# Output tail of the hybrid attention layer: post-norm products, row scales, residual adds and final stores redistributed over the engines

A Trainium2 kernel in raw Bass, reviewed for correctness before it was run.

## The reference

~~~python
import math
import jax, jax.numpy as jnp
from jax import lax
import numpy as np
D_MODEL = 1024
BATCH = 1
SEQ = 256
DEPTH = 1
HEAD_DIM = 64
FOX_HEADS = 8
MOBA_HEADS = 8
FOX_WIDTH = FOX_HEADS * HEAD_DIM
MOBA_WIDTH = MOBA_HEADS * HEAD_DIM
MIX_WIDTH = FOX_WIDTH + MOBA_WIDTH
IN_WIDTH = 4 * FOX_WIDTH + FOX_HEADS + 4 * MOBA_WIDTH
FOX_Q_BLOCK = 128
MOBA_BLOCK = 256
MOBA_TOPK = 3
MOBA_Q_CHUNK = 16
RMS_EPS = 1e-6
kernel_name = "hybrid_fox_moba_block"
def rms_norm(x, g):
    xf = x.astype(jnp.float32)
    y = xf * lax.rsqrt(jnp.mean(xf * xf, axis=-1, keepdims=True) + RMS_EPS)
    return (y * g.astype(jnp.float32)).astype(x.dtype)
def alibi_slopes(n_heads):
    return jnp.asarray(2.0 ** (-8.0 * np.arange(1, n_heads + 1) / n_heads), dtype=jnp.float32)
def split_heads(t, n_heads):
    b, s, _ = t.shape
    return t.reshape(b, s, n_heads, HEAD_DIM).transpose(0, 2, 1, 3)
def merge_heads(t):
    b, h, s, d = t.shape
    return t.transpose(0, 2, 1, 3).reshape(b, s, h * d)
def fox_attention(q, k, v, log_f):
    S = q.shape[2]
    F = jnp.cumsum(log_f, axis=-1)
    scale = HEAD_DIM ** -0.5
    outs = []
    for start in range(0, S, FOX_Q_BLOCK):
        end = start + FOX_Q_BLOCK
        qb = q[:, :, start:end]
        kb = k[:, :, :end]
        vb = v[:, :, :end]
        logits = jnp.einsum('bhtd,bhsd->bhts', qb, kb, preferred_element_type=jnp.float32) * scale
        logits = logits + F[:, :, start:end, None] - F[:, :, None, :end]
        t_pos = jnp.arange(start, end)[:, None]
        s_pos = jnp.arange(end)[None, :]
        logits = jnp.where(s_pos <= t_pos, logits, -jnp.inf)
        p = jax.nn.softmax(logits, axis=-1)
        outs.append(jnp.einsum('bhts,bhsd->bhtd', p.astype(v.dtype), vb))
    return jnp.concatenate(outs, axis=2)
def moba_attention(q, k, v, slopes):
    B, H, S, d = q.shape
    nb = -(-S // MOBA_BLOCK)
    pad = nb * MOBA_BLOCK - S
    kp = jnp.pad(k, ((0, 0), (0, 0), (0, pad), (0, 0)))
    vp = jnp.pad(v, ((0, 0), (0, 0), (0, pad), (0, 0)))
    kblk = kp.reshape(B, H, nb, MOBA_BLOCK, d)
    vblk = vp.reshape(B, H, nb, MOBA_BLOCK, d)
    kmean = jnp.mean(kblk.astype(jnp.float32), axis=3)
    n_sel = min(MOBA_TOPK, nb - 1)
    scale = HEAD_DIM ** -0.5
    n_chunks = S // MOBA_Q_CHUNK
    b_idx = jnp.arange(B)[:, None, None, None]
    h_idx = jnp.arange(H)[None, :, None, None]
    blk_ids = jnp.arange(nb)
    in_blk = jnp.arange(MOBA_BLOCK)
    def chunk_fn(c):
        start = c * MOBA_Q_CHUNK
        qc = lax.dynamic_slice_in_dim(q, start, MOBA_Q_CHUNK, axis=2)
        t_pos = start + jnp.arange(MOBA_Q_CHUNK)
        qblk = start // MOBA_BLOCK
        own_start = qblk * MOBA_BLOCK
        k_own = lax.dynamic_slice_in_dim(kp, own_start, MOBA_BLOCK, axis=2)
        v_own = lax.dynamic_slice_in_dim(vp, own_start, MOBA_BLOCK, axis=2)
        s_own = own_start + in_blk
        dist_own = (t_pos[:, None] - s_own[None, :]).astype(jnp.float32)
        lg_own = jnp.einsum('bhqd,bhkd->bhqk', qc, k_own, preferred_element_type=jnp.float32) * scale
        lg_own = lg_own - slopes[:, None, None] * dist_own
        lg_own = jnp.where(s_own[None, :] <= t_pos[:, None], lg_own, -jnp.inf)
        if n_sel == 0:
            p_own = jax.nn.softmax(lg_own, axis=-1)
            return jnp.einsum('bhqk,bhkd->bhqd', p_own.astype(v.dtype), v_own)
        gate = jnp.einsum('bhqd,bhnd->bhqn', qc.astype(jnp.float32), kmean)
        gate = jnp.where(blk_ids < qblk, gate, -jnp.inf)
        _, sel = lax.top_k(gate, n_sel)
        sel_valid = sel < qblk
        k_sel = kblk[b_idx, h_idx, sel]
        v_sel = vblk[b_idx, h_idx, sel]
        s_sel = sel[..., None] * MOBA_BLOCK + in_blk
        dist_sel = (t_pos[None, None, :, None, None] - s_sel).astype(jnp.float32)
        lg_sel = jnp.einsum('bhqd,bhqnkd->bhqnk', qc, k_sel, preferred_element_type=jnp.float32) * scale
        lg_sel = lg_sel - slopes[None, :, None, None, None] * dist_sel
        lg_sel = jnp.where(sel_valid[..., None], lg_sel, -jnp.inf)
        lg_sel = lg_sel.reshape(B, H, MOBA_Q_CHUNK, n_sel * MOBA_BLOCK)
        p = jax.nn.softmax(jnp.concatenate([lg_sel, lg_own], axis=-1), axis=-1).astype(v.dtype)
        p_sel = p[..., :n_sel * MOBA_BLOCK].reshape(B, H, MOBA_Q_CHUNK, n_sel, MOBA_BLOCK)
        p_own = p[..., n_sel * MOBA_BLOCK:]
        return (jnp.einsum('bhqnk,bhqnkd->bhqd', p_sel, v_sel)
                + jnp.einsum('bhqk,bhkd->bhqd', p_own, v_own))
    outs = lax.map(chunk_fn, jnp.arange(n_chunks))
    return outs.transpose(1, 2, 0, 3, 4).reshape(B, H, S, d)
def setup_inputs(seed: int = 0) -> dict:
    key = jax.random.key(seed)
    kx, k1, k2, k3, k4, k5 = jax.random.split(key, 6)
    x = jax.random.normal(kx, (BATCH, SEQ, D_MODEL), jnp.float32)
    norm_pre_g = 1.0 + 0.02 * jax.random.normal(k1, (DEPTH, D_MODEL), jnp.float32)
    w_in = jax.random.normal(k2, (DEPTH, D_MODEL, IN_WIDTH), jnp.float32) * D_MODEL ** -0.5
    fox_forget_b = jax.random.uniform(k3, (DEPTH, FOX_HEADS), jnp.float32, minval=1.0, maxval=5.0)
    w_out = jax.random.normal(k4, (DEPTH, MIX_WIDTH, D_MODEL), jnp.float32) * MIX_WIDTH ** -0.5
    norm_post_g = 1.0 + 0.02 * jax.random.normal(k5, (DEPTH, D_MODEL), jnp.float32)
    return {"x": x, "norm_pre_g": norm_pre_g, "w_in": w_in, "fox_forget_b": fox_forget_b,
            "w_out": w_out, "norm_post_g": norm_post_g}
def reference(x, norm_pre_g, w_in, fox_forget_b, w_out, norm_post_g):
    sizes = [FOX_WIDTH] * 4 + [FOX_HEADS] + [MOBA_WIDTH] * 4
    offsets = [int(o) for o in np.cumsum(sizes)[:-1]]
    slopes = alibi_slopes(MOBA_HEADS)
    for layer in range(DEPTH):
        h = rms_norm(x, norm_pre_g[layer])
        proj = jnp.einsum('bsd,de->bse', h, w_in[layer])
        q_a, k_a, v_a, g_a, f_a, q_b, k_b, v_b, g_b = jnp.split(proj, offsets, axis=-1)
        log_f = jax.nn.log_sigmoid((f_a + fox_forget_b[layer]).astype(jnp.float32))
        y_a = fox_attention(split_heads(q_a, FOX_HEADS), split_heads(k_a, FOX_HEADS),
                            split_heads(v_a, FOX_HEADS), log_f.transpose(0, 2, 1))
        y_a = merge_heads(y_a) * jax.nn.silu(g_a)
        y_b = moba_attention(split_heads(q_b, MOBA_HEADS), split_heads(k_b, MOBA_HEADS),
                             split_heads(v_b, MOBA_HEADS), slopes)
        y_b = merge_heads(y_b) * jax.nn.silu(g_b)
        y = jnp.einsum('bse,ed->bsd', jnp.concatenate([y_a, y_b], axis=-1), w_out[layer])
        x = x + rms_norm(y, norm_post_g[layer])
    return x
_drawn_inputs = setup_inputs
def setup_inputs(seed=0):
    import zlib
    import numpy as np
    out = dict(_drawn_inputs(seed))
    spreads = {}
    factors = {}
    for name, (base, spread) in spreads.items():
        noise = np.random.default_rng([zlib.crc32(name.encode()), seed]).standard_normal(out[name].shape)
        drawn = base * np.exp(spread * noise) if base else spread * noise
        out[name] = __import__('jax').numpy.asarray(drawn.astype(out[name].dtype))
    for name, factor in factors.items():
        out[name] = (out[name] * factor).astype(out[name].dtype)
    return out
~~~

## The kernel before

This version passed the check below.

Parts that the change does not touch are left out, as marked.

~~~python
from contextlib import ExitStack
import concourse.bass as bass
from concourse import mybir
F32 = mybir.dt.float32
F32R = mybir.dt.float32r
ALU = mybir.AluOpType
ACT = mybir.ActivationFunctionType
P = 128
SEQ = 256
D_MODEL = 1024
HEAD_DIM = 64
HEADS = 8
KT = D_MODEL // P
TT = SEQ // P
PAIRS = 2 * HEADS // 2
FOX_PAIRS = HEADS // 2
HALF = D_MODEL // 2
UNIT = 1024
V_UNITS = PAIRS * P * D_MODEL // (P * UNIT)
G_UNITS, QK_UNITS = PAIRS, 2 * PAIRS
UNITS = V_UNITS + G_UNITS + QK_UNITS
QK_0 = V_UNITS + G_UNITS
RING = 4
OUT_OWN = 4
EPS = 1e-6
SCALE = HEAD_DIM ** -0.5
MASKED = -1e32
PARTS = ("hi", "lo")
X_LOADS = 4
WARM_UP = 8
N_CONST = 4
PASSES = ((0, 0), (0, 1), (1, 0))
NB = P + SEQ
def hybrid_layer(nc, xt, x, g_pre, w_units, w_f, f_bias, w_out, g_post, out):
    ctx = ExitStack()
    def sb(name, shape, dt=F32):
        return ctx.enter_context(nc.sbuf_tensor(name, shape, dt))
    def sem(name):
        return ctx.enter_context(nc.semaphore(name))
    with ctx:
# ... lines 41 to 52 left out
        wo = [sb(f"wo_{n}", [P, OUT_OWN, D_MODEL], F32R) for n in PARTS]
        v = sb("v", [P, 2 * TT, D_MODEL], F32R)
        v_pair = sb("v_pair", [P, 2, 2 * TT, P], F32R)
        q_hi = sb("q_hi", [P, 2, SEQ], F32R)
        q_lo = sb("q_lo", [P, 2, SEQ], F32R)
# ... lines 58 to 70 left out
        rrow = sb("rrow", [P, SEQ])
        ms = sb("ms", [P, TT])
        root = sb("root", [P, TT])
        rstd = sb("rstd", [P, TT])
        newton = sb("newton", [P, 2, TT])
        neg_max = sb("neg_max", [P, 4])
        row_sum = sb("row_sum", [P, 4])
        row_inv = sb("row_inv", [P, 4])
        out_sq = sb("out_sq", [P, 5])
        y = xg
        diag = bias[:, 0, 0:SEQ].rearrange("p (t n) -> p t n", t=TT)
        decay = squares
        x_nat = x_t[:, :, :].rearrange("p a b -> p (a b)").rearrange("p (t d) -> p t d", t=TT)
        fz = logits[0:HEADS, :, :].rearrange("p a n -> p (a n)").rearrange("p (a n) -> p a n", n=SEQ)
        ones_row = probs[0:HEADS, 0, 0:SEQ]
        f_neg = probs[0:HEADS, 1, 0:SEQ]
        junk = squares[:, :, :].rearrange("p a b -> p (a b)").rearrange("p (t d) -> p t d", t=TT)
        y_post = h32[:, :, :].rearrange("p a b -> p (a b)").rearrange("p (t d) -> p t d", t=TT)
        decay_dram = nc.dram_tensor("decay_rows_scratch", (HEADS, SEQ), F32, kind="Internal").ap()
        bank = [ctx.enter_context(nc.psum_tensor(f"bank{b}", [P, HALF], F32)) for b in range(8)]
# ... lines 91 to 96 left out
        pv_ps = bank[6][:, :].rearrange("p (a n) -> p a n", a=2)
        out_groups = [(0, slice(0, HALF), bank[7][:, :]), (0, slice(HALF, D_MODEL), bank[0][:, :]),
                      (1, slice(0, HALF), bank[1][:, :]), (1, slice(HALF, HALF + SEQ), bank[2][:, 0:SEQ]),
                      (1, slice(HALF + SEQ, D_MODEL), bank[3][:, 0:SEQ])]
        head_rows = [slice(0, HEAD_DIM), slice(HEAD_DIM, P)]
        s_g_in, s_wf_in, s_fb_in = sem("g_pre_in"), sem("w_f_in"), sem("f_bias_in")
        s_x_in = [sem(f"x_in{c}") for c in range(X_LOADS)]
# ... lines 104 to 111 left out
        s_ohi, s_olo = sem("out_unit_hi"), sem("out_unit_lo")
        s_pool, s_dve = sem("pool_chain"), sem("dve_chain")
        s_ones, s_const = sem("ones"), sem("constants")
        s_xghi, s_xglo = sem("xg_hi"), sem("xg_lo")
        s_table = sem("activation_table")
        s_wfg, s_f = sem("wfg_ready"), sem("f_ready")
        s_sq, s_sqsum, s_ssq = sem("squares_done"), sem("square_sums"), sem("ssq_ready")
        s_ms, s_root, s_rstd = sem("mean_square"), sem("root_ready"), sem("rstd_ready")
        s_diag, s_rbc, s_rrow = sem("diag_ready"), sem("rstd_broadcast"), sem("rrow_ready")
        s_fabs, s_fexp, s_fln = sem("f_abs"), sem("f_exp"), sem("f_ln")
        s_decay, s_decay_st, s_decay_in = sem("decay_rows"), sem("decay_stored"), sem("decay_in")
        s_h32, s_hhi, s_hlo = sem("h32_ready"), sem("h_hi"), sem("h_lo")
        s_vhi, s_vlo = sem("v_hi"), sem("v_lo")
        s_gmul, s_gate = sem("gate_products"), sem("gates_ready")
        s_qhi, s_qlo = sem("q_hi"), sem("q_lo")
        s_khi, s_klo = sem("k_hi"), sem("k_lo")
        s_qk = sem("scores_ready")
        s_bias = sem("bias_ready")
        s_logits = sem("logits_ready")
        s_exp = sem("exp_done")
        s_inv, s_norm = sem("row_inv_ready"), sem("probs_normed")
        s_pt = sem("probs_transposed")
        s_pthi, s_ptlo = sem("pt_hi"), sem("pt_lo")
        s_pv = sem("pv_ready")
        s_y, s_yhi, s_ylo = sem("y_ready"), sem("y_hi"), sem("y_lo")
        s_group = sem("out_group")
        s_osq, s_oms, s_oroot = sem("out_squares"), sem("out_mean_square"), sem("out_root")
        s_ypost, s_yscaled = sem("y_post_ready"), sem("y_post_scaled")
        s_fin = [[sem(f"fin_ready{t}{c}") for c in range(2)] for t in range(TT)]
        s_stored = sem("stored")
        block = ctx.enter_context(nc.Block())
        @block.sync
        def _(sp):
            n = KT // X_LOADS
            sp.dma_start(gpre_col[:, :], g_pre).then_inc(s_g_in, 16)
            for c in range(X_LOADS):
                sp.dma_start(x_t[:, n * c:n * c + n, :], xt[:, n * c:n * c + n, :]).then_inc(s_x_in[c], 16)
                if c == 0:
                    sp.dma_start(wf[:, :, :], w_f).then_inc(s_wf_in, 16)
                    sp.dma_start(raw[:, c, 0:HALF], w_units[c, :, 0:HALF]).then_inc(s_raw_half, 16)
                if c == 0:
                    sp.dma_start(raw[:, c, HALF:], w_units[c, :, HALF:]).then_inc(s_raw_in[c], 16)
                else:
                    sp.dma_start(raw[:, c, :], w_units[c]).then_inc(s_raw_in[c], 16)
            sp.dma_start(fb_col[:, :], f_bias).then_inc(s_fb_in, 16)
            def load_unit(r, s):
                sp.wait_ge(s_lo, r * RING + s + 1 - RING)
                sp.dma_start(raw[:, s, :], w_units[r * RING + s]).then_inc(s_raw_in[s], 16)
            for s in range(RING):
                load_unit(1, s)
            for u in range(V_UNITS, QK_0 + RING):
                load_unit(u // RING, u % RING)
                j = (u - V_UNITS - 3) // 2
                if u % 2 and 0 <= j < OUT_OWN:
                    if j > 1:
                        sp.wait_ge(s_olo, j - 1)
                    sp.dma_start(raw_out[:, j % 2, :], w_out[j]).then_inc(s_raw_out_in[j % 2], 16)
            sp.dma_start(gpost_row[:, :], g_post[0:1, :].to_broadcast((P, D_MODEL))).then_inc(s_gpost_in, 16)
            for s in range(RING):
                load_unit(QK_0 // RING + 1, s)
            sp.wait_ge(s_vlo, 2 * TT)
            for i in range(1, PAIRS + 1):
                if i > 2:
                    sp.wait_ge(s_pv, i - 2)
                sp.dma_start(v_pair[:, (i - 1) % 2, :, :].bitcast(F32),
                             v[:, :, (i - 1) * P:i * P].bitcast(F32)).then_inc(s_vpair_in[(i - 1) % 2], 16)
                for u in range(QK_0 + 6 + 2 * i, QK_0 + 8 + 2 * i):
                    if u < UNITS:
                        load_unit(u // RING, u % RING)
                    elif u < UNITS + RING:
                        sp.wait_ge(s_lo, u + 1 - RING)
                        sp.dma_start(raw[:, u % RING, :], w_out[OUT_OWN + u - UNITS]).then_inc(s_raw_in[u % RING], 16)
            sp.wait_ge(s_h32, KT)
            sp.dma_start(x_nat, x).then_inc(s_xnat_in, 16)
            for t, c in ((0, 0), (0, 1), (1, 0)):
                sp.wait_ge(s_fin[t][c], 1)
                sp.dma_start(out[t, :, c * HALF:(c + 1) * HALF],
                             x_nat[:, t, c * HALF:(c + 1) * HALF]).then_inc(s_stored, 16)
            sp.wait_ge(s_stored, 16 * 2 * TT)
        @block.gpsimd
        def _(pool):
            done = [0]
            def link(ins):
                done[0] += 1
                ins.then_inc(s_pool, 1)
                pool.wait_ge(s_pool, done[0])
            pool.memset(ones[:, :], 1.0).then_inc(s_ones, 1)
            link(pool.memset(ident[:, :], 0.0))
            pool.affine_select(out=ident[:, :], in_=ident[:, :], compare_op=ALU.not_equal, fill=1.0,
                               base=0, pattern=[[-1, P]], channel_multiplier=1).then_inc(s_const, 1)
            for part in k_wide:
                pool.memset(part[:, :, :].bitcast(F32), 0.0).then_inc(s_const, 1)
            pool.memset(ones_row, 1.0).then_inc(s_const, 1)
            pool.memset(causal[:, :], 0.0).then_inc(s_pool, 1)
            pool.iota(dist[:, 0:P], pattern=[[1, P]], base=0, channel_multiplier=-1,
                      allow_small_or_imprecise_dtypes=True).then_inc(s_pool, 1)
            pool.iota(dist[:, P:NB], pattern=[[1, SEQ]], base=-P, channel_multiplier=-1,
                      allow_small_or_imprecise_dtypes=True).then_inc(s_pool, 1)
            for n in range(HEADS):
                pool.memset(slope_col[:, n:n + 1], 2.0 ** (-8.0 * (n + 1) / HEADS) / SCALE).then_inc(s_pool, 1)
            done[0] += 3 + HEADS
            pool.wait_ge(s_pool, done[0])
            for m in (causal, dist):
                for lo, hi, base in ((0, P, 0), (P, NB, P)):
                    pool.affine_select(out=m[:, lo:hi], in_=m[:, lo:hi], compare_op=ALU.is_ge, fill=MASKED,
                                       base=base, pattern=[[-1, hi - lo]], channel_multiplier=1).then_inc(s_pool, 1)
                    done[0] += 1
            n = KT // X_LOADS
            for c in range(1, X_LOADS):
                pool.wait_ge(s_sq, c + 1)
                link(pool.tensor_tensor(squares[:, 0:n, :], squares[:, 0:n, :], squares[:, n * c:n * c + n, :], ALU.add))
            pool.tensor_tensor(squares[:, 0, :], squares[:, 0, :], squares[:, 1, :], ALU.add).then_inc(s_sqsum, 1)
            def fox_bias(i):
                for lo, hi in ((0, P), (P, NB)):
                    last = pool.tensor_tensor(bias[:, :, lo:hi], decay[:, bass.ds(2 * i, 2), 0:hi - lo],
                                              causal[:, lo:hi].unsqueeze(1).to_broadcast((P, 2, hi - lo)), ALU.add)
                    if lo == 0:
                        last.then_inc(s_bias, 1)
# ... lines 230 to 250 left out
            for j in range(OUT_OWN - 1):
                out_unit_low(j)
            pool.wait_ge(s_pool, done[0])
            pool.wait_ge(s_decay_in, 16)
            fox_bias(0)
            out_unit_low(OUT_OWN - 1)
            pool.wait_ge(s_logits, 4)
            norm_probs(0)
            fox_bias(1)
            with pool.Fori(2, FOX_PAIRS) as i:
                norm_probs(i - 1)
                pool.wait_ge(s_logits, 4 * i)
                fox_bias(i)
                y_low(i - 2)
            with pool.Fori(FOX_PAIRS, PAIRS) as i:
                norm_probs(i - 1)
                pool.wait_ge(s_logits, 4 * i)
                moba_bias(i)
                y_low(i - 2)
            norm_probs(PAIRS - 1)
            y_low(PAIRS - 2)
            y_low(PAIRS - 1)
            pool.wait_ge(s_xnat_in, 16)
            pool.wait_ge(s_ypost, 2)
            pool.wait_ge(s_rstd, 2)
            pool.tensor_tensor(y_post[:, 0, HALF:], y_post[:, 0, HALF:], rstd[:, 0:1].to_broadcast((P, HALF)),
                               ALU.mult).then_inc(s_yscaled, 1)
            pool.wait_ge(s_yscaled, 1)
            pool.tensor_tensor(x_nat[:, 0, HALF:], x_nat[:, 0, HALF:], y_post[:, 0, HALF:], ALU.add).then_inc(s_fin[0][1], 1)
        @block.scalar
        def _(act):
            def unit_high(s, n, used=None):
                act.wait_ge(s_raw_in[s], n)
                if used is not None:
                    act.wait_ge(s_used, used)
                nc.scalar.activation(w[0][:, s, :], raw[:, s, :], ACT.Copy).then_inc(s_hi, 1)
            def out_unit_high(j):
                act.wait_ge(s_raw_out_in[j % 2], 16 * (j // 2 + 1))
                nc.scalar.activation(wo[0][:, j, :], raw_out[:, j % 2, :], ACT.Copy).then_inc(s_ohi, 1)
            act.wait_ge(s_ones, 1)
            nc.scalar.activation(root[:, 0:1], ones[:, 0:1], ACT.Copy).then_inc(s_table, 1)
            act.wait_ge(s_g_in, 16)
            n = KT // X_LOADS
            def square(c):
                nc.scalar.activation(squares[:, n * c:n * c + n, :], x_t[:, n * c:n * c + n, :],
                                     ACT.Square).then_inc(s_sq, 1)
            for c in range(X_LOADS):
                act.wait_ge(s_x_in[c], 16)
                for j in range(n * c, n * c + n):
                    nc.scalar.activation(xg[0][:, j, :], x_t[:, j, :], ACT.Copy,
                                         scale=gpre_col[:, j:j + 1]).then_inc(s_xghi, 1)
                if c == 0:
                    act.wait_ge(s_raw_half, 16)
                    nc.scalar.activation(w[0][:, 0, 0:HALF], raw[:, 0, 0:HALF], ACT.Copy).then_inc(s_half_hi, 1)
                    act.wait_ge(s_raw_in[0], 16)
                    nc.scalar.activation(w[0][:, 0, HALF:], raw[:, 0, HALF:], ACT.Copy).then_inc(s_hi, 1)
                else:
                    unit_high(c, 16)
                    square(c - 1)
# ... lines 310 to 316 left out
            def value_high(c):
                act.wait_ge(s_used, 4 * c + 4)
                act.wait_ge(s_rstd, 1)
                for t in range(TT):
                    nc.scalar.activation(v[:, t, c * HALF:(c + 1) * HALF], v_banks[c][t][:, :], ACT.Copy,
                                         scale=rstd[:, t:t + 1]).then_inc(s_vhi, 1)
            unit_high(3, 32, 4)
            value_high(0)
            unit_high(0, 48, 5)
            act.wait_ge(s_fabs, 1)
            nc.scalar.activation(fz[:, 1, :], fz[:, 1, :], ACT.Exp, scale=-1.0).then_inc(s_fexp, 1)
            act.wait_ge(s_fexp, 1)
            nc.scalar.activation(fz[:, 2, :], fz[:, 1, :], ACT.Ln, bias=1.0).then_inc(s_fln, 1)
            unit_high(1, 48, 6)
            value_high(1)
            def gate_round(r):
                for s in range(RING):
# ... lines 334 to 337 left out
                    if r > V_UNITS // RING and s % 2 == 0:
                        part = slice(s // 2 * KT // 2, (s // 2 + 1) * KT // 2)
                        act.wait_ge(s_h32, (s // 2 + 1) * KT // 2)
                        nc.scalar.activation(h[0][:, part, :], h32[:, part, :], ACT.Copy).then_inc(s_hhi, 1)
                    if s % 2:
                        out_unit_high(r * 2 - V_UNITS // 2 + s // 2)
# ... lines 344 to 347 left out
            def probs_high(i):
                act.wait_ge(s_pt, i + 1)
                nc.scalar.activation(p_t0[0][:, :, :], pt0_ps, ACT.Copy).then_inc(s_pthi, 1)
                nc.scalar.activation(p_t1[0][:, :, :], pt1_ps, ACT.Copy).then_inc(s_pthi, 1)
            def exps(i):
                for a in range(2):
                    act.wait_ge(s_logits, 4 * i + 2 * a + 2)
                    for t, (lo, hi) in enumerate(((0, P), (P, NB))):
                        c = 2 * a + t
                        nc.scalar.activation(probs[:, a, lo:hi], logits[:, a, lo:hi], ACT.Exp,
                                             bias=neg_max[:, c:c + 1], scale=-1.0,
                                             accum_out=row_sum[:, c:c + 1]).then_inc(s_exp, 1)
            def y_high(i):
                act.wait_ge(s_y, 2 * i + 2)
                nc.scalar.activation(y[0][:, bass.ds(i, 1), :], y32[:, :].unsqueeze(1), ACT.Copy).then_inc(s_yhi, 1)
            def query_high(i, b):
                act.wait_ge(s_used, QK_0 + 1 + 2 * i)
                nc.scalar.activation(q_hi[:, b, :], bank[0][:, 0:SEQ], ACT.Copy).then_inc(s_qhi, 1)
            def key_high(i):
                act.wait_ge(s_used, QK_0 + 2 + 2 * i)
                for a, own in enumerate(head_rows):
                    nc.scalar.activation(k_wide[0][own, a, :], bank[1][own, 0:SEQ], ACT.Copy).then_inc(s_khi, 1)
            def gates_silu():
                act.wait_ge(s_gmul, PAIRS)
# ... lines 372 to 383 left out
                if first != 1:
                    exps(i - 1)
                if first == 2:
                    unit_high((2 * b + 3) % RING, n, 2 * i + QK_0)
                key_high(i)
            act.wait_ge(s_const, N_CONST)
            attend(0, 0, 16 * (QK_0 // RING + 1), first=1)
            attend(1, 1, 16 * (QK_0 // RING + 2), first=2)
            attend(2, 0, 16 * (QK_0 // RING + 2), fresh=True)
            attend(3, 1, 16 * (QK_0 // RING + 3))
            with act.Fori(2, PAIRS // 2) as it:
                for b in range(2):
                    attend(2 * it + b, b, 16 * (it + QK_0 // RING + 1 + b))
            unit_high(2, 16 * (UNITS // RING + 1), UNITS - 1)
            y_high(PAIRS - 3)
            probs_high(PAIRS - 2)
            unit_high(3, 16 * (UNITS // RING + 1), UNITS)
            exps(PAIRS - 1)
            y_high(PAIRS - 2)
            probs_high(PAIRS - 1)
            y_high(PAIRS - 1)
            nc.scalar.activation(junk[:, 0, 0:1], rstd[:, 0:1], ACT.Sqrt).then_inc(s_table, 1)
            act.wait_ge(s_table, 2)
            for n, (t, cols, group) in enumerate(out_groups):
                act.wait_ge(s_group, n + 1)
                nc.scalar.activation(junk[:, t, cols], group, ACT.Square, accum_out=out_sq[:, n:n + 1]).then_inc(s_osq, 1)
                if cols.stop == D_MODEL:
                    act.wait_ge(s_oms, t + 1)
                    nc.scalar.activation(root[:, t:t + 1], ms[:, t:t + 1], ACT.Sqrt).then_inc(s_oroot, 1)
            act.wait_ge(s_fin[TT - 1][1], 1)
            act.dma_start(out[TT - 1, :, HALF:], x_nat[:, TT - 1, HALF:]).then_inc(s_stored, 16)
        @block.vector
        def _(dve):
            done = [0]
            def link(ins):
                done[0] += 1
                ins.then_inc(s_dve, 1)
                dve.wait_ge(s_dve, done[0])
            def unit_low(s, count):
                dve.wait_ge(s_hi, count)
                nc.vector.tensor_tensor(w[1][:, s, :], raw[:, s, :], w[0][:, s, :].bitcast(F32),
                                        ALU.subtract).then_inc(s_lo, 1)
            dve.wait_ge(s_g_in, 16)
            dve.wait_ge(s_wf_in, 16)
            nc.vector.tensor_tensor(wf[:, :, :], wf[:, :, :],
                                    gpre_col[:, :].unsqueeze(2).to_broadcast((P, KT, HEADS)), ALU.mult).then_inc(s_wfg, 1)
            for j in range(KT):
                if j == KT // X_LOADS:
                    dve.wait_ge(s_half_hi, 1)
                    nc.vector.tensor_tensor(w[1][:, 0, 0:HALF], raw[:, 0, 0:HALF], w[0][:, 0, 0:HALF].bitcast(F32),
                                            ALU.subtract).then_inc(s_half_lo, 1)
                    dve.wait_ge(s_hi, 1)
                    nc.vector.tensor_tensor(w[1][:, 0, HALF:], raw[:, 0, HALF:], w[0][:, 0, HALF:].bitcast(F32),
                                            ALU.subtract).then_inc(s_lo, 1)
                elif j and j % (KT // X_LOADS) == 0:
                    unit_low(j // (KT // X_LOADS) - 1, j // (KT // X_LOADS))
                dve.wait_ge(s_xghi, j + 1)
                nc.vector.scalar_tensor_tensor(out=xg[1][:, j, :], in0=x_t[:, j, :], scalar=gpre_col[:, j:j + 1],
                                               in1=xg[0][:, j, :].bitcast(F32), op0=ALU.mult,
                                               op1=ALU.subtract).then_inc(s_xglo, 1)
            for u in range(X_LOADS - 1, 7):
                unit_low(u % RING, u + 1)
            dve.wait_ge(s_ssq, 1)
            nc.vector.tensor_scalar(ms[:, :], ssq_ps[:, 0:TT], 1.0 / D_MODEL, EPS, ALU.mult, ALU.add).then_inc(s_ms, 1)
            dve.wait_ge(s_root, 1)
            inv, step = newton[:, 0, :], newton[:, 1, :]
            link(nc.vector.reciprocal(inv, root[:, :]))
            link(nc.vector.tensor_tensor(step, inv, inv, ALU.mult))
            link(nc.vector.tensor_tensor(step, step, ms[:, :], ALU.mult))
            link(nc.vector.tensor_scalar(step, step, -0.5, 1.5, ALU.mult, ALU.add))
            nc.vector.tensor_tensor(rstd[:, :], inv, step, ALU.mult).then_inc(s_rstd, 1)
            dve.wait_ge(s_rstd, 1)
            dve.wait_ge(s_const, N_CONST)
            for t in range(TT):
                nc.vector.tensor_scalar(diag[:, t, :], ident[:, :], rstd[:, t:t + 1], None, ALU.mult).then_inc(s_diag, 1)
            unit_low(3, 8)
            def value_low(c):
                for t in range(TT):
                    dve.wait_ge(s_vhi, 2 * c + t + 1)
                    cols = slice(c * HALF, (c + 1) * HALF)
                    nc.vector.scalar_tensor_tensor(out=v[:, TT + t, cols], in0=v_banks[c][t][:, :],
                                                   scalar=rstd[:, t:t + 1], in1=v[:, t, cols].bitcast(F32),
                                                   op0=ALU.mult, op1=ALU.subtract).then_inc(s_vlo, 1)
            dve.wait_ge(s_rbc, 1)
# ... lines 468 to 471 left out
            link(nc.vector.tensor_tensor(fz[:, 0, :], f_ps[0:HEADS, 0:SEQ], rrow[0:HEADS, :], ALU.mult))
            link(nc.vector.tensor_scalar(fz[:, 0, :], fz[:, 0, :], fb_col[:, :], None, ALU.add))
            link(nc.vector.tensor_scalar(fz[:, 1, :], fz[:, 0, :], -1.0, None, ALU.mult))
            nc.vector.tensor_tensor(fz[:, 1, :], fz[:, 1, :], fz[:, 0, :], ALU.max).then_inc(s_fabs, 1)
# ... lines 476 to 480 left out
            link(nc.vector.scalar_tensor_tensor(out=fz[:, 1, :], in0=fz[:, 2, :], scalar=1.0 / SCALE, in1=f_neg,
                                                op0=ALU.mult, op1=ALU.subtract))
            nc.vector.tensor_tensor_scan(fz[:, 0, :], ones_row, fz[:, 1, :], 0.0, ALU.mult, ALU.add).then_inc(s_decay, 1)
            value_low(1)
            def gate_round(r):
                for s in range(RING):
# ... lines 487 to 496 left out
                    if r > V_UNITS // RING and s % 2 == 0:
                        dve.wait_ge(s_hhi, s // 2 + 1)
                        part = slice(s // 2 * KT // 2, (s // 2 + 1) * KT // 2)
                        nc.vector.tensor_tensor(h[1][:, part, :], h32[:, part, :], h[0][:, part, :].bitcast(F32),
                                                ALU.subtract).then_inc(s_hlo, 1)
# ... lines 502 to 513 left out
            def row_logits(i, a):
                for t, (lo, hi, ps) in enumerate(((0, P, s0_ps), (P, NB, s1_ps))):
                    c = 2 * a + t
                    nc.vector.tensor_tensor_reduce(out=logits[:, a, lo:hi], in0=ps[:, a, :], in1=bias[:, a, lo:hi],
                                                   scale=-SCALE, scalar=3.0e38, op0=ALU.add, op1=ALU.min,
                                                   accum_out=neg_max[:, c:c + 1]).then_inc(s_logits, 1)
            def row_inverses(i):
# ... lines 521 to 531 left out
            def gated(i):
                dve.wait_ge(s_pv, i + 1)
                for a in range(2):
                    rows = slice(a * HEAD_DIM, (a + 1) * HEAD_DIM)
                    nc.vector.tensor_tensor(y32[rows, :].unsqueeze(1), pv_ps[rows, a:a + 1, :],
                                            gate[rows, bass.ds(i, 1), :], ALU.mult).then_inc(s_y, 1)
# ... lines 538 to 554 left out
                    unit_low((2 * b + 3) % RING, QK_0 + 4 + 2 * i)
                key_low(i)
                if first == 0:
                    if not (isinstance(i, int) and i == 2):
                        dve.wait_ge(s_ylo, i - 2)
                    gated(i - 2)
            attend(0, 0, first=1)
            attend(1, 1, first=2)
            dve.wait_ge(s_gate, 1)
            attend(2, 0)
            attend(3, 1)
            with dve.Fori(2, PAIRS // 2) as it:
                for b in range(2):
                    attend(2 * it + b, b)
            unit_low(2, UNITS + 3)
            probs_low(PAIRS - 2, PAIRS - 1)
            row_logits(PAIRS - 1, 0)
            row_logits(PAIRS - 1, 1)
            unit_low(3, UNITS + 4)
            row_inverses(PAIRS - 1)
            dve.wait_ge(s_ylo, PAIRS - 2)
            gated(PAIRS - 2)
            probs_low(PAIRS - 1)
            dve.wait_ge(s_ylo, PAIRS - 1)
            gated(PAIRS - 1)
            dve.wait_ge(s_gpost_in, 16)
            dve.wait_ge(s_xnat_in, 16)
            def times_g(n):
                t, cols, group = out_groups[n]
                dve.wait_ge(s_osq, n + 1)
                nc.vector.tensor_tensor(y_post[:, t, cols], group, gpost_row[:, cols], ALU.mult).then_inc(s_ypost, 1)
            def out_rstd(t, groups):
                r, a, m = newton[:, 0, t:t + 1], newton[:, 1, t:t + 1], ms[:, t:t + 1]
                for n in groups:
                    dve.wait_ge(s_osq, n + 1)
                    if n == groups[0]:
                        ins = nc.vector.tensor_scalar(m, out_sq[:, n:n + 1], 1.0 / D_MODEL, EPS, ALU.mult, ALU.add)
                    else:
                        ins = nc.vector.scalar_tensor_tensor(out=m, in0=out_sq[:, n:n + 1], scalar=1.0 / D_MODEL,
                                                             in1=m, op0=ALU.mult, op1=ALU.add)
                    if n != groups[-1]:
                        link(ins)
                ins.then_inc(s_oms, 1)
                times_g(groups[-1])
                dve.wait_ge(s_oms, t + 1)
                link(nc.vector.tensor_scalar(a, m, -0.5, None, ALU.mult))
                dve.wait_ge(s_oroot, t + 1)
                link(nc.vector.reciprocal(r, root[:, t:t + 1]))
                link(nc.vector.scalar_tensor_tensor(out=a, in0=r, scalar=a, in1=r, op0=ALU.mult, op1=ALU.mult))
                nc.vector.scalar_tensor_tensor(out=rstd[:, t:t + 1], in0=a, scalar=1.5, in1=r, op0=ALU.add,
                                               op1=ALU.mult).then_inc(s_rstd, 1)
                dve.wait_ge(s_rstd, t + 2)
            def residual(t, c, groups):
                dve.wait_ge(s_ypost, groups)
                cols = slice(c * HALF, (c + 1) * HALF)
                nc.vector.scalar_tensor_tensor(out=x_nat[:, t, cols], in0=y_post[:, t, cols], scalar=rstd[:, t:t + 1],
                                               in1=x_nat[:, t, cols], op0=ALU.mult, op1=ALU.add).then_inc(s_fin[t][c], 1)
            times_g(0)
            out_rstd(0, (0, 1))
            times_g(2)
            residual(0, 0, 1)
            times_g(3)
            out_rstd(1, (2, 3, 4))
            residual(1, 0, 3)
            residual(1, 1, 5)
        @block.tensor
        def _(pe):
            def products(dst, stationary, moving, count):
                n = 0
                for j in range(count):
                    for a, b in PASSES:
                        n += 1
                        last = nc.tensor.matmul(dst, stationary(a, j), moving(b, j), start=n == 1,
                                                stop=n == count * len(PASSES))
                return last
            def value_half(u, n):
                c, m = divmod(u, V_UNITS // 2)
                j = 2 * m + n
                if u == 0 and n == 0:
                    pe.wait_ge(s_half_lo, 1)
                else:
                    pe.wait_ge(s_lo, u + 1)
                if c == 0:
                    pe.wait_ge(s_xglo, j + 1)
                for a, b in PASSES:
                    for t in range(TT):
                        last = nc.tensor.matmul(v_banks[c][t][:, :], xg[a][:, j, t * P:(t + 1) * P],
                                                w[b][:, u % RING, n * HALF:(n + 1) * HALF],
                                                start=j == 0 and (a, b) == PASSES[0],
                                                stop=j == KT - 1 and (a, b) == PASSES[-1])
                return last
            def value_unit(u):
                value_half(u, 0)
                value_half(u, 1).then_inc(s_used, 1)
# ... lines 649 to 666 left out
            pe.wait_ge(s_sqsum, 1)
            for t in range(TT):
                last = nc.tensor.matmul(ssq_ps[:, t:t + 1], squares[:, 0, t * P:(t + 1) * P], ones[:, 0:1],
                                        start=True, stop=True)
            last.then_inc(s_ssq, 1)
            for u in range(4, 6):
                value_unit(u)
            pe.wait_ge(s_diag, TT)
            for t in range(TT):
                last = nc.tensor.matmul(rrow_ps[:, t * P:(t + 1) * P], ones[:, :], diag[:, t, :], start=True, stop=True)
            last.then_inc(s_rbc, 1)
# ... lines 678 to 695 left out
            def scores(i, b):
# ... lines 697 to 699 left out
                pe.wait_ge(s_klo, 2 * i + 2)
                for dst, rows, keys in ((s0_ps, slice(0, P), P), (s1_ps, slice(P, SEQ), SEQ)):
                    nc.tensor.matmul(dst, q_hi[:, b, rows], k_wide[0][:, :, 0:keys], start=True, stop=False)
                    nc.tensor.matmul(dst, q_hi[:, b, rows], k_wide[1][:, :, 0:keys], start=False, stop=False)
# ... lines 704 to 712 left out
            def values(i, b, loads):
# ... lines 714 to 716 left out
                for n, (t, (x, z)) in enumerate(order):
                    dst = pv_ps if t == 0 else pv_ps[:, :, P:SEQ]
                    last = nc.tensor.matmul(dst, v_pair[:, b, x * TT + t, :], (p_t0, p_t1)[t][z][:, :, :],
                                            start=n == 0, stop=n == len(order) - 1)
                last.then_inc(s_pv, 1)
            def query(i, b):
# ... lines 723 to 753 left out
            def out_part(g, pairs):
                t, cols, dst = out_groups[g]
                for p in pairs:
                    for a, b in PASSES:
                        wide = wo[b][:, p, cols] if p < OUT_OWN else w[b][:, p - OUT_OWN, cols]
                        last = nc.tensor.matmul(dst, y[a][:, p, t * P:(t + 1) * P], wide,
                                                start=p == 0 and (a, b) == PASSES[0],
# ... lines 761 to 786 left out
            for g, first in enumerate((6, 6, 4, 4, 4)):
                out_part(g, range(first, PAIRS)).then_inc(s_group, 1)
def kernel(**inputs):
    import numpy as np
# ... lines 791 to 797 left out
    starts = np.cumsum([0] + widths)
    cols = {n: w_in[:, s:s + width] for n, s, width in zip(names, starts, widths)}
    def tiles(m):
        return m.reshape(KT, P, m.shape[1]).transpose(1, 0, 2)
    units = [tiles(m)[:, 2 * n:2 * n + 2].reshape(P, UNIT) for m in (cols["va"], cols["vb"]) for n in range(KT // 2)]
    def pair_unit(kind, p):
        m = cols[kind + ("a" if p < FOX_PAIRS else "b")]
        c = (p % FOX_PAIRS) * P
        return tiles(m[:, c:c + P]).reshape(P, UNIT)
# ... lines 807 to 809 left out
    arrays = {
        "xt": tiles(x.T),
        "x": x.reshape(TT, P, D_MODEL).transpose(1, 0, 2),
        "g_pre": np.asarray(inputs["norm_pre_g"])[0].reshape(KT, P).T,
        "w_units": np.stack(units),
        "w_f": tiles(cols["fa"]),
        "f_bias": np.asarray(inputs["fox_forget_b"])[0].reshape(HEADS, 1),
        "w_out": np.asarray(inputs["w_out"])[0].reshape(PAIRS, P, D_MODEL),
# ... lines 818 to 821 left out
    aps = {n: nc.dram_tensor("in_" + n, a.shape, mybir.dt.from_np(a.dtype), kind="ExternalInput").ap()
           for n, a in arrays.items()}
    aps["out"] = nc.dram_tensor("out_0", (TT, P, D_MODEL), F32, kind="ExternalOutput").ap()
# ... lines 825 to 828 left out
~~~

## The change

The change shortens the end of the kernel, after the output projection. The last 256 columns of the second token tile are scaled by ScalarE and added to the residual by GpSimd, while VectorE handles the other columns. The products with the post-norm gain are issued between the steps of the mean-square sum, and in the second tile they start as soon as their PSUM group is complete. The last store is split in two, so that SP and ACT each send one part.

~~~diff
--- before.py
+++ after.py
@@ -137,8 +137,9 @@
         s_group = sem("out_group")
         s_osq, s_oms, s_oroot = sem("out_squares"), sem("out_mean_square"), sem("out_root")
         s_ypost, s_yscaled = sem("y_post_ready"), sem("y_post_scaled")
         s_fin = [[sem(f"fin_ready{t}{c}") for c in range(2)] for t in range(TT)]
+        s_last = sem("fin_last_columns")
         s_stored = sem("stored")
         block = ctx.enter_context(nc.Block())
         @block.sync
         def _(sp):
@@ -186,9 +187,11 @@
             for t, c in ((0, 0), (0, 1), (1, 0)):
                 sp.wait_ge(s_fin[t][c], 1)
                 sp.dma_start(out[t, :, c * HALF:(c + 1) * HALF],
                              x_nat[:, t, c * HALF:(c + 1) * HALF]).then_inc(s_stored, 16)
-            sp.wait_ge(s_stored, 16 * 2 * TT)
+            sp.wait_ge(s_last, 1)
+            sp.dma_start(out[1, :, HALF + SEQ:], x_nat[:, 1, HALF + SEQ:]).then_inc(s_stored, 16)
+            sp.wait_ge(s_stored, 16 * (2 * TT + 1))
         @block.gpsimd
         def _(pool):
             done = [0]
             def link(ins):
@@ -276,8 +279,11 @@
             pool.tensor_tensor(y_post[:, 0, HALF:], y_post[:, 0, HALF:], rstd[:, 0:1].to_broadcast((P, HALF)),
                                ALU.mult).then_inc(s_yscaled, 1)
             pool.wait_ge(s_yscaled, 1)
             pool.tensor_tensor(x_nat[:, 0, HALF:], x_nat[:, 0, HALF:], y_post[:, 0, HALF:], ALU.add).then_inc(s_fin[0][1], 1)
+            pool.wait_ge(s_yscaled, 2)
+            pool.tensor_tensor(x_nat[:, 1, HALF + SEQ:], x_nat[:, 1, HALF + SEQ:], y_post[:, 1, HALF + SEQ:],
+                               ALU.add).then_inc(s_last, 1)
         @block.scalar
         def _(act):
             def unit_high(s, n, used=None):
                 act.wait_ge(s_raw_in[s], n)
@@ -409,10 +415,14 @@
                 nc.scalar.activation(junk[:, t, cols], group, ACT.Square, accum_out=out_sq[:, n:n + 1]).then_inc(s_osq, 1)
                 if cols.stop == D_MODEL:
                     act.wait_ge(s_oms, t + 1)
                     nc.scalar.activation(root[:, t:t + 1], ms[:, t:t + 1], ACT.Sqrt).then_inc(s_oroot, 1)
-            act.wait_ge(s_fin[TT - 1][1], 1)
-            act.dma_start(out[TT - 1, :, HALF:], x_nat[:, TT - 1, HALF:]).then_inc(s_stored, 16)
+            act.wait_ge(s_ypost, len(out_groups))
+            act.wait_ge(s_rstd, TT + 1)
+            nc.scalar.activation(y_post[:, 1, HALF + SEQ:], y_post[:, 1, HALF + SEQ:], ACT.Copy,
+                                 scale=rstd[:, 1:2]).then_inc(s_yscaled, 1)
+            act.wait_ge(s_fin[1][1], 1)
+            act.dma_start(out[1, :, HALF:HALF + SEQ], x_nat[:, 1, HALF:HALF + SEQ]).then_inc(s_stored, 16)
         @block.vector
         def _(dve):
             done = [0]
             def link(ins):
@@ -580,9 +590,9 @@
             dve.wait_ge(s_gpost_in, 16)
             dve.wait_ge(s_xnat_in, 16)
             def times_g(n):
                 t, cols, group = out_groups[n]
-                dve.wait_ge(s_osq, n + 1)
+                dve.wait_ge(s_osq if t == 0 else s_group, n + 1)
                 nc.vector.tensor_tensor(y_post[:, t, cols], group, gpost_row[:, cols], ALU.mult).then_inc(s_ypost, 1)
             def out_rstd(t, groups):
                 r, a, m = newton[:, 0, t:t + 1], newton[:, 1, t:t + 1], ms[:, t:t + 1]
                 for n in groups:
@@ -593,10 +603,10 @@
                         ins = nc.vector.scalar_tensor_tensor(out=m, in0=out_sq[:, n:n + 1], scalar=1.0 / D_MODEL,
                                                              in1=m, op0=ALU.mult, op1=ALU.add)
                     if n != groups[-1]:
                         link(ins)
+                        times_g(n + 1)
                 ins.then_inc(s_oms, 1)
-                times_g(groups[-1])
                 dve.wait_ge(s_oms, t + 1)
                 link(nc.vector.tensor_scalar(a, m, -0.5, None, ALU.mult))
                 dve.wait_ge(s_oroot, t + 1)
                 link(nc.vector.reciprocal(r, root[:, t:t + 1]))
@@ -605,19 +615,18 @@
                                                op1=ALU.mult).then_inc(s_rstd, 1)
                 dve.wait_ge(s_rstd, t + 2)
             def residual(t, c, groups):
                 dve.wait_ge(s_ypost, groups)
-                cols = slice(c * HALF, (c + 1) * HALF)
+                cols = slice(0, HALF) if c == 0 else slice(HALF, HALF + SEQ)
                 nc.vector.scalar_tensor_tensor(out=x_nat[:, t, cols], in0=y_post[:, t, cols], scalar=rstd[:, t:t + 1],
                                                in1=x_nat[:, t, cols], op0=ALU.mult, op1=ALU.add).then_inc(s_fin[t][c], 1)
             times_g(0)
             out_rstd(0, (0, 1))
+            residual(0, 0, 1)
             times_g(2)
-            residual(0, 0, 1)
-            times_g(3)
             out_rstd(1, (2, 3, 4))
             residual(1, 0, 3)
-            residual(1, 1, 5)
+            residual(1, 1, 4)
         @block.tensor
         def _(pe):
             def products(dst, stationary, moving, count):
                 n = 0
~~~

## The check

The check is the build for the chip, then a run in the instruction-level simulator with its race detector on. The run must end, and the outputs must be finite and agree with the reference within bounds. The ways it can end:

A. it passes
B. a data race: two accesses to the same memory (SBUF, PSUM or DRAM) that nothing orders, a PSUM bank conflict among them
C. a semaphore race: a wait that different increments can meet, or an increment or clear that is not ordered with a wait and can change what the wait sees
D. deadlock or hang: instructions wait on each other for ever, whether the build finds the cycle, the simulator stops, or the run times out
E. NaN or inf turns up in an output or on the way
F. wrong values: finite, but they differ from the reference by more than the check allows
G. a read of memory that was never written or still holds another tile's data, or an access out of bounds
H. the build refuses the kernel: no space, an operand or instruction that the hardware rules do not allow, or a check of the builder such as low-precision accumulation
I. the chip stops the program with an error

## The review, before the run

**`s_yscaled`, the place that deserves the least trust.**
- Before the change it had one producer, GpSimd. Now ACT increments it too: `nc.scalar.activation(y_post[:, 1, HALF + SEQ:], ...).then_inc(s_yscaled, 1)`.
- GpSimd still executes `pool.wait_ge(s_yscaled, 1)` between scaling `y_post[:, 0, HALF:]` and adding it into `x_nat[:, 0, HALF:]`. That wait must mean "the GpSimd multiply has finished".
- ACT's increment needs `s_ypost` at 5 and `s_rstd` at 3, both produced by VectorE. In the tail, VectorE waits on `s_gpost_in`, `s_xnat_in`, `s_osq`, `s_group`, `s_oms`, `s_oroot`, `s_ypost`, `s_rstd` and its own chain. None of these comes from the GpSimd multiply.
- The multiply's result goes only to the GpSimd add, then through `s_fin[0][1]` to SP. Nothing orders ACT's increment after GpSimd's increment or after the wait for 1.
- If GpSimd is late, ACT brings the count to 1. The wait then passes while the multiply is still in flight, and the add may read unscaled data.
- Expected timing hides this. The 512-column GpSimd multiply takes a little over 1 µs, while VectorE still has one residual, three products and a Newton chain to run. A detector that judges by order rather than by time still sees a threshold that either increment can meet.
- `pool.wait_ge(s_yscaled, 2)` is sound, because it needs both increments.

**PSUM reads in the second tile.**
- `dve.wait_ge(s_osq if t == 0 else s_group, n + 1)` lets VectorE read bank 1, 2 or 3 while ACT squares the same group.
- Both are ordered after the PE writes by `s_group`, so no value can change.
- The Trainium skill's PSUM page says that two engines reading one bank and quadrant at once collide on the chip. A detector that counts read against read would report this earlier in the run. One that requires a write would not.

**Counts.**
- Products run in order 0, 1, 2, 3, 4, so `s_ypost` reaches 5. `residual(0, 0, 1)`, `residual(1, 0, 3)` and `residual(1, 1, 4)` need groups 0, 2 and 3, and GpSimd's wait for 2 needs group 1. All match.
- `s_rstd` reaches 1 early, then 2 and 3. ACT's `TT + 1` is 3.
- `s_stored` receives three SP stores, the new SP store and one ACT store. That makes 80, which equals `16 * (2 * TT + 1)`, and this wait needs every increment.
- `s_last` has one increment and one wait.

**Deadlock.** ACT squares groups 0 and 1 before waiting for `s_oms` 1, and VectorE needs only `s_osq` 2 for that. For the second tile, ACT's fifth square needs only PE, and VectorE's final sum follows it. ACT's scaling precedes its wait for `s_fin[1][1]`, which VectorE reaches without ACT's scaling. No cycle appears.

**Buffers.**
- `y_post[:, 1, 768:]` is written by VectorE, scaled by ACT after `s_ypost` 5, and read by GpSimd after `s_yscaled` 2.
- VectorE's last residual now stops at column 768, so it no longer touches the columns GpSimd adds.
- The two halves stored from `x_nat[:, 1, HALF:]` are disjoint and cover it.
- `out_rstd` still calls `link(ins)` before the next step reads `m`. The interleaved products touch neither `m` nor `newton`.

**Shapes and numerics.** The ACT scale is a `[P, 1]` fp32 operand, and the new operands are all 256 columns in SBUF. Nothing is read unwritten. The new path is a multiply then an add in fp32, the same arithmetic as the existing GpSimd path.

Chances: A 0.15, B 0.14, C 0.66, D 0.01, E 0.005, F 0.015, G 0.005, H 0.01, I 0.005.

Forecast: C

## The result

The version failed with a data race.

~~~text
PsumBankConflict: PSUM bank conflict (core 0): Activation READ(bank1) and the earlier DVE READ(bank1) both use PSUM bank 1, partitions 0-31, and nothing orders them: the earlier instruction is DVE instruction #222 and engine Activation is only synchronized with DVE instructions through #216. Two engines may not access one 2048-byte PSUM bank within the same 32-partition quadrant at the same time, reads included and whether or not their bytes overlap (here partitions 0-127 on DVE and 0-127 on Activation): the bank is one single-ported RAM per partition and the hardware does not arbitrate. On trn2 the NEFF runs to completion and NRT reports TRAINIUM_NC_ERROR_TYPE_PSUM_COLLISION (NRT_EXEC_COMPLETED_WITH_ERR, code 1004), a colliding read can return corrupted data and a colliding Activation or DVE write is mostly dropped; measured for every pairing of a PE write, an Activation read or write and a DVE read or write in one block, clean across quadrants and across banks. Order the two with a semaphore wait, or put them on different banks. (neuron-cc's scheduler fences such pairs, in a pass concourse does not run; Tile serializes the accesses to each PSUM bank.)
Prior Instruction I-1047 : DVE TensorTensor wait:S[out_group]>=3 out=[dt.float32@h32_set+1024:[[2048, 128], [1, 512]]] in=[dt.float32@bank1_set:[[512, 128], [1, 512]], dt.float32@gpost_row_set:[[1024, 128], [1, 512]]] op=AluOpType.mult  update:S[y_post_ready]++1
Current Instruction I-644 : ACT Activation wait:S[out_group]>=3 out=[dt.float32@squares_set+1024:[[2048, 128], [1, 512]], dt.float32@out_sq_set+2:[[5, 128], [1, 1]]] in=[dt.float32@bank1_set:[[512, 128], [1, 512]], 0, 1, 0] func=ActivationFunctionType.Square  update:S[out_squares]++1
~~~

## The repair

A later version passed the same check. Against the failing version:

~~~diff
--- before.py
+++ after.py
@@ -132,19 +132,19 @@
         s_inv, s_norm = sem("row_inv_ready"), sem("probs_normed")
         s_pt = sem("probs_transposed")
         s_pthi, s_ptlo = sem("pt_hi"), sem("pt_lo")
         s_pv = sem("pv_ready")
         s_y, s_yhi, s_ylo = sem("y_ready"), sem("y_hi"), sem("y_lo")
         s_group = sem("out_group")
         s_osq, s_oms, s_oroot = sem("out_squares"), sem("out_mean_square"), sem("out_root")
         s_ypost, s_yscaled = sem("y_post_ready"), sem("y_post_scaled")
         s_fin = [[sem(f"fin_ready{t}{c}") for c in range(2)] for t in range(TT)]
-        s_last = sem("fin_last_columns")
+        s_yscaled_last, s_last = sem("last_columns_scaled"), sem("fin_last_columns")
         s_stored = sem("stored")
         block = ctx.enter_context(nc.Block())
         @block.sync
         def _(sp):
             n = KT // X_LOADS
             sp.dma_start(gpre_col[:, :], g_pre).then_inc(s_g_in, 16)
             for c in range(X_LOADS):
                 sp.dma_start(x_t[:, n * c:n * c + n, :], xt[:, n * c:n * c + n, :]).then_inc(s_x_in[c], 16)
                 if c == 0:
@@ -274,19 +274,19 @@
             y_low(PAIRS - 2)
             y_low(PAIRS - 1)
             pool.wait_ge(s_xnat_in, 16)
             pool.wait_ge(s_ypost, 2)
             pool.wait_ge(s_rstd, 2)
             pool.tensor_tensor(y_post[:, 0, HALF:], y_post[:, 0, HALF:], rstd[:, 0:1].to_broadcast((P, HALF)),
                                ALU.mult).then_inc(s_yscaled, 1)
             pool.wait_ge(s_yscaled, 1)
             pool.tensor_tensor(x_nat[:, 0, HALF:], x_nat[:, 0, HALF:], y_post[:, 0, HALF:], ALU.add).then_inc(s_fin[0][1], 1)
-            pool.wait_ge(s_yscaled, 2)
+            pool.wait_ge(s_yscaled_last, 1)
             pool.tensor_tensor(x_nat[:, 1, HALF + SEQ:], x_nat[:, 1, HALF + SEQ:], y_post[:, 1, HALF + SEQ:],
                                ALU.add).then_inc(s_last, 1)
         @block.scalar
         def _(act):
             def unit_high(s, n, used=None):
                 act.wait_ge(s_raw_in[s], n)
                 if used is not None:
                     act.wait_ge(s_used, used)
                 nc.scalar.activation(w[0][:, s, :], raw[:, s, :], ACT.Copy).then_inc(s_hi, 1)
@@ -413,19 +413,19 @@
             for n, (t, cols, group) in enumerate(out_groups):
                 act.wait_ge(s_group, n + 1)
                 nc.scalar.activation(junk[:, t, cols], group, ACT.Square, accum_out=out_sq[:, n:n + 1]).then_inc(s_osq, 1)
                 if cols.stop == D_MODEL:
                     act.wait_ge(s_oms, t + 1)
                     nc.scalar.activation(root[:, t:t + 1], ms[:, t:t + 1], ACT.Sqrt).then_inc(s_oroot, 1)
             act.wait_ge(s_ypost, len(out_groups))
             act.wait_ge(s_rstd, TT + 1)
             nc.scalar.activation(y_post[:, 1, HALF + SEQ:], y_post[:, 1, HALF + SEQ:], ACT.Copy,
-                                 scale=rstd[:, 1:2]).then_inc(s_yscaled, 1)
+                                 scale=rstd[:, 1:2]).then_inc(s_yscaled_last, 1)
             act.wait_ge(s_fin[1][1], 1)
             act.dma_start(out[1, :, HALF:HALF + SEQ], x_nat[:, 1, HALF:HALF + SEQ]).then_inc(s_stored, 16)
         @block.vector
         def _(dve):
             done = [0]
             def link(ins):
                 done[0] += 1
                 ins.then_inc(s_dve, 1)
                 dve.wait_ge(s_dve, done[0])
@@ -585,50 +585,53 @@
             dve.wait_ge(s_ylo, PAIRS - 2)
             gated(PAIRS - 2)
             probs_low(PAIRS - 1)
             dve.wait_ge(s_ylo, PAIRS - 1)
             gated(PAIRS - 1)
             dve.wait_ge(s_gpost_in, 16)
             dve.wait_ge(s_xnat_in, 16)
             def times_g(n):
                 t, cols, group = out_groups[n]
-                dve.wait_ge(s_osq if t == 0 else s_group, n + 1)
-                nc.vector.tensor_tensor(y_post[:, t, cols], group, gpost_row[:, cols], ALU.mult).then_inc(s_ypost, 1)
+                dve.wait_ge(s_osq, n + 1)
+                kept = group if n == 3 else y_post[:, t, cols]
+                nc.vector.tensor_tensor(kept, group, gpost_row[:, cols], ALU.mult).then_inc(s_ypost, 1)
             def out_rstd(t, groups):
                 r, a, m = newton[:, 0, t:t + 1], newton[:, 1, t:t + 1], ms[:, t:t + 1]
                 for n in groups:
                     dve.wait_ge(s_osq, n + 1)
                     if n == groups[0]:
                         ins = nc.vector.tensor_scalar(m, out_sq[:, n:n + 1], 1.0 / D_MODEL, EPS, ALU.mult, ALU.add)
                     else:
                         ins = nc.vector.scalar_tensor_tensor(out=m, in0=out_sq[:, n:n + 1], scalar=1.0 / D_MODEL,
                                                              in1=m, op0=ALU.mult, op1=ALU.add)
                     if n != groups[-1]:
                         link(ins)
-                        times_g(n + 1)
                 ins.then_inc(s_oms, 1)
+                times_g(groups[-1])
                 dve.wait_ge(s_oms, t + 1)
                 link(nc.vector.tensor_scalar(a, m, -0.5, None, ALU.mult))
                 dve.wait_ge(s_oroot, t + 1)
                 link(nc.vector.reciprocal(r, root[:, t:t + 1]))
                 link(nc.vector.scalar_tensor_tensor(out=a, in0=r, scalar=a, in1=r, op0=ALU.mult, op1=ALU.mult))
                 nc.vector.scalar_tensor_tensor(out=rstd[:, t:t + 1], in0=a, scalar=1.5, in1=r, op0=ALU.add,
                                                op1=ALU.mult).then_inc(s_rstd, 1)
                 dve.wait_ge(s_rstd, t + 2)
             def residual(t, c, groups):
                 dve.wait_ge(s_ypost, groups)
-                cols = slice(0, HALF) if c == 0 else slice(HALF, HALF + SEQ)
-                nc.vector.scalar_tensor_tensor(out=x_nat[:, t, cols], in0=y_post[:, t, cols], scalar=rstd[:, t:t + 1],
+                cols = out_groups[groups - 1][1]
+                kept = out_groups[3][2] if groups == 4 else y_post[:, t, cols]
+                nc.vector.scalar_tensor_tensor(out=x_nat[:, t, cols], in0=kept, scalar=rstd[:, t:t + 1],
                                                in1=x_nat[:, t, cols], op0=ALU.mult, op1=ALU.add).then_inc(s_fin[t][c], 1)
             times_g(0)
             out_rstd(0, (0, 1))
+            times_g(2)
             residual(0, 0, 1)
-            times_g(2)
+            times_g(3)
             out_rstd(1, (2, 3, 4))
             residual(1, 0, 3)
             residual(1, 1, 4)
         @block.tensor
         def _(pe):
             def products(dst, stationary, moving, count):
                 n = 0
                 for j in range(count):
                     for a, b in PASSES:
~~~

## Which parts matter

Each of these was run through the same check:

- the repair without its part at lines 607 to 609 (from `times_g(n + 1)`) of the failing version: passed the check
- only the part of the repair at lines 594 to 595 (from `dve.wait_ge(s_osq if t == 0 else s_group, n + 1)`) of the failing version: failed with a semaphore race ("SemaphoreRace: Activation (I-653) increments semaphore 178:y_post_scaled from 1 to 2 and is not ordered after Pool (I-310)'s wait for it >= 1, which can be met by Pool (I-308) (incremented it to 1) and also by this update: on hardware the wait may pass after either.")
- the repair without its part at lines 283 to 283 (from `pool.wait_ge(s_yscaled, 2)`) of the failing version: deadlocked ("DeadlockException: Deadlock detected! / simulate(): machine quiescent with 6 timeline(s) still parked — deadlock: /   core 0 I-159: parked on SemWait { wait: SyncWait { sync_type: semaphore, id: 184, ant_name: Some("fin_last_columns"), wait_mode: sem_ge_imm, wait_value: Some(1), wait_reg: None }, receive_overhead_ns: 0 }")
- the repair without its part at lines 422 to 422 (from `scale=rstd[:, 1:2]).then_inc(s_yscaled, 1)`) of the failing version: failed with a semaphore race ("SemaphoreRace: Activation (I-653) increments semaphore 178:y_post_scaled from 1 to 2 and is not ordered after Pool (I-310)'s wait for it >= 1, which can be met by Pool (I-308) (incremented it to 1) and also by this update: on hardware the wait may pass after either.")
- the repair without its part at lines 619 to 625 (from `cols = slice(0, HALF) if c == 0 else slice(HALF, HALF + SEQ)`) of the failing version: deadlocked ("DeadlockException: Deadlock detected! / simulate(): machine quiescent with 6 timeline(s) still parked — deadlock: /   core 0 I-159: parked on SemWait { wait: SyncWait { sync_type: semaphore, id: 184, ant_name: Some("fin_last_columns"), wait_mode: sem_ge_imm, wait_value: Some(1), wait_reg: None }, receive_overhead_ns: 0 }")
- only the part of the repair at lines 141 to 141 (from `s_last = sem("fin_last_columns")`) of the failing version: failed with a data race, as before

## Why

**The fault.** The change replaces the wait in `times_g` by `dve.wait_ge(s_osq if t == 0 else s_group, n + 1)`. For the second token tile, VectorE's product no longer waits for ScalarE's square of the same group, but for the PE's matmuls.

ScalarE waits on the same count before it reads the same bank: `act.wait_ge(s_group, n + 1)`, then `ACT.Square` on `group`. For n = 2 the group is `bank[1][:, :]`, and both readers start from `s_group` at 3. The two instructions in the message carry exactly that wait: DVE TensorTensor and ACT Activation, both with `S[out_group]>=3` and `bank1_set` as input.

Nothing orders one after the other. VectorE's `times_g(2)` waits on nothing that the square of group 2 increments. ScalarE's last wait on VectorE before that square is `act.wait_ge(s_oms, t + 1)` at t = 0.

The message agrees. Going back from `times_g(2)`, the compute instructions are `residual(0, 0, 1)`, the `rstd` product, the `a` product, the reciprocal, the scaling of `m`, and then the instruction that increments `s_oms`. That is six back, from #222 to #216, if waits are not numbered. By the code, groups 3 and 4 have the same unordered pair on banks 2 and 3; the tool stopped at the first.

**What removes it.** The restored `dve.wait_ge(s_osq, n + 1)` does. ScalarE's square of the same group increments `s_osq`, so VectorE's read follows ScalarE's. This cures the conflict; it does not merely silence the check. The run with only the part at lines 594 to 595 no longer reports a bank conflict. It goes on to a semaphore race on `y_post_scaled`.

**A second fault.** That race is independent of the first. GpSimd's `pool.wait_ge(s_yscaled, 1)` can be met by GpSimd's multiply or by the new ScalarE increment, and nothing orders that increment after the wait. It is reached later, so the bank conflict hid it.

The new semaphore `s_yscaled_last` removes it, and three lines must go together: the declaration, ScalarE's increment and GpSimd's wait. Without the ScalarE line the semaphore race remains. Without the GpSimd line, `s_yscaled` never reaches 2 and SP parks on `fin_last_columns`. The part at line 141 alone, which only declares the semaphore, fails as before.

**What has nothing to do with it.** Moving the products back out of the sum loop (lines 607 to 609) is not needed for either fault: without it the repair passes. That run does not show the combination to be right. By the code it calls `times_g(3)` twice, and `kept = group if n == 3` makes the product in place, so the gain is applied twice to 256 columns. The reference draws that gain as 1 plus 0.02 times noise, and the check let it through.

The lines at 619 to 625 are needed by the repair's own choices, its order of products and product 3 kept in bank 2, which the last residual must then read there; neither fault needs them. Without them no call makes product 3 once the sum loop has lost its calls. `s_ypost` then stops at 4, `act.wait_ge(s_ypost, len(out_groups))` is never met, and `fin_last_columns` is never raised.

Keeping product 3 in bank 2 orders nothing. No run separates it from the restored wait.

**Not settled.** The failing version with only the `s_osq` wait and the three semaphore lines should be enough by the code (not run). No run shows how far the two reads overlap in time.

## On a chip

Yes, whenever the two reads overlap, and both wait for the same `s_group` count. The Trainium skill's PSUM page reports that ScalarE and VectorE reads of one bank and quadrant raised `PSUM_COLLISION` on every execute, with status 1004 and mostly wrong data for the colliding readers. Those measurements forced an overlap; how often this kernel's timing produces one is not shown.

## The review in hindsight

The review named the cause and chose another letter. Its paragraph on PSUM reads quotes the faulty wait, names banks 1, 2 and 3, and says that two engines reading one bank collide on the chip.

The step that went wrong is "Both are ordered after the PE writes by `s_group`, so no value can change", followed by "One that requires a write would not." The first treats a bank as memory in which only a write matters. The Trainium skill's PSUM page, which the review cites, says that colliding reads return wrong data. The second assumes, without support, that the detector may ignore reads, although that page counts reads against reads as collisions and the check counts a bank conflict as a data race.

The order of failure could also be read from the code. ScalarE's squares in the loop over `out_groups` come before its new increment of `s_yscaled`, so the conflict on bank 1 is met first. The review itself says "earlier in the run".

The semaphore race it forecast is real. A run of part of the repair reports it with the increment and wait that the review described, once the bank conflict is gone. The counts it closed for `s_ypost`, `s_rstd` and `s_last` are contradicted by no run.

## What to carry to other kernels

When a change lets an engine start earlier by waiting on the producer instead of on another reader, check whether both readers touch the same PSUM bank and quadrant. There, reads by two engines need an order just as a read and a write do. When a second engine begins to increment an existing semaphore, go back to every older wait on it and ask which increments can meet it. With two faults found, forecast the one whose later instruction comes first in the order of execution, and mend both.
